# A change to a kernel

A Trainium2 kernel in raw Bass. Each change is traced through the code before it is run; then its result is given, and at the end why.

## The inputs

From the reference program:

~~~python
D_MODEL = 1024
BATCH = 1
SEQ = 512
DEPTH = 1
DEC_BATCH = 1
DEC_SEQ = 32
PAST_LEN = 512
CHUNK = 64
N_HEADS = 16
Q_LORA = 256
KV_LORA = 128
NOPE_DIM = 64
ROPE_DIM = 32
V_DIM = 64
QK_DIM = NOPE_DIM + ROPE_DIM
ROPE_THETA = 10000.0
Q_BLOCK = 128
LRU_WIDTH = D_MODEL
LRU_BLOCKS = 8
LRU_BLOCK_W = LRU_WIDTH // LRU_BLOCKS
LRU_CONV_W = 4
RG_C = 8.0
D_FF = 2816
FFN_CONV_W = 3
EPS = 1e-6
N_IN = Q_LORA + KV_LORA + ROPE_DIM + LRU_WIDTH + 2 * D_MODEL
IN_SPLITS = (Q_LORA,
             Q_LORA + KV_LORA,
             Q_LORA + KV_LORA + ROPE_DIM,
             Q_LORA + KV_LORA + ROPE_DIM + LRU_WIDTH,
             Q_LORA + KV_LORA + ROPE_DIM + LRU_WIDTH + D_MODEL)
kernel_name = 'hybrid_mla_rglru_convffn_stream_step'
~~~

The reference program's inputs, by name, type and shape:

~~~text
x_prompt: float32 [1, 512, 1024]
x_sample: float32 [1, 32, 1024]
cache_kv_latent: float32 [1, 1, 512, 128]
cache_k_rope: float32 [1, 1, 512, 32]
state_lru_h: float32 [1, 1, 1024]
state_lru_conv: float32 [1, 1, 3, 1024]
state_ffn_conv: float32 [1, 1, 2, 5632]
g_mix_norm: float32 [1, 1024]
w_in: float32 [1, 1024, 3488]
g_q_a: float32 [1, 256]
w_q_b: float32 [1, 256, 1536]
g_kv_a: float32 [1, 128]
w_kv_b: float32 [1, 128, 2048]
g_qn: float32 [1, 64]
g_qr: float32 [1, 32]
g_kn: float32 [1, 64]
g_kr: float32 [1, 32]
lru_conv_w: float32 [1, 4, 1024]
lru_conv_b: float32 [1, 1024]
w_rg: float32 [1, 8, 128, 128]
b_rg: float32 [1, 1024]
w_ig: float32 [1, 8, 128, 128]
b_ig: float32 [1, 1024]
lru_lambda: float32 [1, 1024]
w_out: float32 [1, 1024, 1024]
g_ffn_norm: float32 [1, 1024]
w_up: float32 [1, 1024, 5632]
ffn_conv_w: float32 [1, 3, 5632]
ffn_conv_b: float32 [1, 5632]
w_down: float32 [1, 2816, 1024]
~~~

## The kernel

This version passes the check below. Parts that the changes do not touch are left out, as marked.

~~~python
import numpy as np
import concourse.bass as bass
from concourse import mybir
from concourse.alu_op_type import AluOpType as ALU
F32 = mybir.dt.float32
F32R = mybir.dt.float32r
I32 = mybir.dt.int32
ACT = mybir.ActivationFunctionType
X = mybir.AxisListType.X
P = 128
D = 1024
KD = D // P
SEQ, DEC, PAST = 512, 32, 512
CHUNK = 64
NH, NOPE, ROPE, VD = 16, 64, 32, 64
QK = NOPE + ROPE
HR = ROPE // 2
QL, KVL = 256, 128
NQ = QL // P
FF = 2816
KF = FF // P
LAT = QL + KVL + ROPE
EPS = 1e-6
THETA = 10000.0
MASKED = -1e30
SCALE = QK ** -0.5
S0 = SEQ
T = S0 + DEC
HT = T // 2
PAD = 4
LEAD = 4
US = SEQ + PAD
TU = US + DEC
HU = TU // 2
NK = SEQ + PAST + DEC
NKT = NK // P + 1
LASTP = P - DEC
NT = SEQ // P
TOK = [(i * P, 0, P) for i in range(NT)] + [(S0, LASTP, DEC)]
NTT = len(TOK)
V_GMIX, V_CW, V_CB, V_BR, V_BI, V_LAM, V_H0, V_CS, V_GFF, V_GQA = 0, 8, 40, 48, 56, 64, 72, 80, 104, 112
V_N = V_GQA + NQ
# ... lines 43 to 49 stand in the diff
I_G = I_IN + NF
I_OUT = I_G + 12
I_UP = I_OUT + KD
I_DOWN = I_UP + NU
N_ITEMS = I_DOWN + 3 * KD
G_OUT = NF
G_UP = G_OUT + KD
G_DOWN = G_UP + NU
NP_ = NH // 2
EARLY = 6
def gate_of(item):
    return ("BA"[item % 2], 2 + (item - I_G) // 2)
def gate_count(kind, m):
    return 2 * m + (1 if (kind == "A") == (m < 2) else 2)
def fills(p):
    return [I_G + 2 * p, I_G + 2 * p + 1] if p < 5 else [I_G + 5 + p] if p < 7 else []
class Count:
    def __init__(self, sem):
        self.sem, self.n, self.term = sem, 0, 0
    def on(self, instruction, by=1):
        instruction.then_inc(self.sem, by)
        self.n += by
        return self.value()
    def value(self):
        return self.n + self.term if not isinstance(self.term, int) else self.n
class Loop:
    def __init__(self, eng, trips, counts):
        self.fori, self.trips, self.counts = eng.Fori(0, trips), trips, counts
    def __enter__(self):
# ... lines 79 to 88 left out
def layer(nc, i, c, o):
    from contextlib import ExitStack
    ctx = ExitStack()
    with ctx:
# ... lines 93 to 119 left out
        U = fixed("U", [P, KD, LEAD + TU])
# ... lines 121 to 130 left out
        xnh = fixed("xnh", [P, KD, T], F32R)
        xnl = fixed("xnl", [P, KD, T], F32R)
# ... lines 133 to 205 left out
        PS = ctx.enter_context(nc.psum_tensor("PS", [P, 8, 512], F32))
# ... lines 207 to 251 left out
        s_free = sem("product_evacuated")
        s_dve, s_act, s_pool = sem("dve_step"), sem("act_step"), sem("pool_step")
        s_vecT, s_vec = sem("vectors_transposed"), sem("vectors_ready")
        s_xTd, s_xTa = sem("x_transposed"), sem("xT_ready")
        s_xg, s_xgh, s_xgl = sem("x_scaled"), sem("x_tile_hi"), sem("x_tile_lo")
        s_ss, s_ms, s_rsg = sem("sums_of_squares"), sem("mean_squares"), sem("rsqrt_guess")
        s_rsn, s_rsb, s_rs = sem("x_rms_inverse"), sem("x_rms_spread"), sem("x_rms_ready")
        s_mask, s_mask1, s_cpre = sem("masks_in"), sem("second_masks_in"), sem("cleared_first")
# ... lines 260 to 264 left out
        s_lru, s_lrui, s_lrut, s_iu = sem("lru_gates"), sem("lru_gates_read"), sem("lru_tanh"), sem("lru_gated_input")
        s_a2, s_m2, s_mult, s_bt = sem("lru_a2"), sem("lru_m2"), sem("lru_mult"), sem("lru_b")
# ... lines 267 to 303 left out
        def _(sp):
# ... lines 305 to 335 left out
            def w_in_item(t):
                kind, n = FIRST[t - I_IN] if t < I_G else gate_of(t)
# ... lines 338 to 356 left out
            for t in range(I_IN, I_IN + 11):
# ... lines 358 to 367 left out
            for t in range(I_IN + 11, I_IN + 16):
# ... lines 369 to 374 left out
            for t in range(I_IN + 16, I_G + 5):
# ... lines 376 to 418 left out
        def _(pool):
# ... lines 420 to 450 left out
            def scale_rotation():
                pool.wait_ge(s_krr, 2)
                pool.wait_ge(s_gqr, 1)
                for half in range(2):
                    g = bc[:, KVL + NOPE + half * HR:KVL + NOPE + (half + 1) * HR]
                    g = g.unsqueeze(1).unsqueeze(1).to_broadcast([P, NTT, 2, HR])
                    step.on(nc.gpsimd.tensor_tensor(rope[:, :, :, half * HR:(half + 1) * HR], rope_in[:, :, :, :], g, ALU.mult))
                pool.wait_ge(s_pool, step.value())
            def sample_fold():
                pool.wait_ge(s_nn, NTT)
                nc.gpsimd.tensor_tensor(fold, ident[:, 0:R2], ident[:, R2:], ALU.add).then_inc(s_fold, 1)
            def rotate(q):
                qr = Qn[q % 2][:, :, :, NOPE:]
                q1, q2 = Qn[q % 2][:, :, :, NOPE:NOPE + HR], Qn[q % 2][:, :, :, NOPE + HR:]
                pool.wait_ge(s_qn, q + 1)
                for n in range(2):
                    by = rope[:, :, n, :].unsqueeze(2).to_broadcast([P, NTT, 2, ROPE])
                    step.on(nc.gpsimd.tensor_tensor(rot[:, n, :, :, :], qr, by, ALU.mult))
                pool.wait_ge(s_pool, step.value())
                nc.gpsimd.tensor_tensor(q1, rot[:, 0, :, :, 0:HR], rot[:, 1, :, :, HR:], ALU.subtract)
                nc.gpsimd.tensor_tensor(q2, rot[:, 1, :, :, 0:HR], rot[:, 0, :, :, HR:], ALU.add).then_inc(s_qr, 1)
            def mix(p):
                o_p, h_p = gate("A", p), U[:, p, LEAD:LEAD + T]
                pool.wait_ge(s_o, 3 * p + 3)
                pool.wait_ge(s_ri, p + 1)
                step.on(nc.gpsimd.tensor_tensor(o_p, o_p, sums[:, :], ALU.mult))
                pool.wait_ge(s_pool, step.value())
                pool.wait_ge(s_hb, p + 1)
# ... lines 479 to 485 stand in the diff
                pool.wait_ge(s_a2, n + 1)
                step.on(nc.gpsimd.memset(U[:, n, LEAD + US - 1:LEAD + US], 0.0))
                pool.wait_ge(s_bt, n + 1)
                nc.gpsimd.tensor_copy(uc(n)[:, US - 1:US], vec[:, V_H0 + n:V_H0 + n + 1]).then_inc(s_h0, 1)
            for n in range(4):
                conv_tail(n)
                pool.wait_ge(s_lrui, n + 1)
                lru_weights(n + 4)
            conv_tail(4)
            sample_starts(0)
            sample_starts(1)
            conv_tail(5)
            sample_starts(2)
            conv_tail(6)
            conv_tail(7)
            scale_rotation()
            rotate(0)
            sample_fold()
            for n in range(3, 6):
                sample_starts(n)
            for p in range(NP_):
                if p + 1 < NP_:
                    rotate(p + 1)
                if p == 0:
                    sample_starts(6)
                    sample_starts(7)
                if p:
                    mix(p - 1)
# ... lines 514 to 550 left out
        def _(act):
            step = Count(s_act)
            def link(ins):
                act.wait_ge(s_act, step.on(ins))
            def split_hi(t, slot, loaded, n=KD * P):
                act.wait_ge(s_w[slot % 4], loaded)
                if not isinstance(t, int) or t >= I_IN + 2:
                    act.wait_ge(s_used, t - 1)
                nc.scalar.activation(hi[:, slot % 2, 0:n], raw[:, slot % 4, 0:n], ACT.Copy).then_inc(s_hi, 1)
            def output_split_hi(r):
                t = I_OUT + r
                act.wait_ge(s_w[t % 4], 16 * (t // 4 + 1))
                nc.scalar.activation(out_hi[r - 2][:, :], raw[:, t % 4, :], ACT.Copy).then_inc(s_hi, 1)
            def rsqrt_guess(dst, src, sem_):
                link(nc.scalar.activation(dst, src, ACT.Ln))
                nc.scalar.activation(dst, dst, ACT.Exp, scale=-0.5).then_inc(sem_, 1)
            def x_hi(part):
                t, k0, k1 = XPARTS[part]
                act.wait_ge(s_xg, part + 1)
                nc.scalar.activation(x_tile(xnh, t, k0, k1), xg[:, t % 2, k0:k1, 0:TOK[t][2]], ACT.Copy).then_inc(s_xgh, 1)
            def x_kept(t):
                act.wait_ge(s_xTd, parts_of(t))
                nc.scalar.activation(x_tile(xT, t, 0, KD), x_columns(t, 0, KD), ACT.Copy).then_inc(s_xTa, 1)
            def latent_split_hi(q):
                act.wait_ge(s_w[q], 16)
                nc.scalar.activation(lw_hi[:, q, :], raw[:, q, 0:2 * LAT], ACT.Copy).then_inc(s_hi, 1)
            def squares(t):
                _, p0, _ = TOK[t]
                if t:
                    act.wait_ge(s_ss, t)
                nc.scalar.activation(junk[p0:, :], xnat[p0:, t, :], ACT.Square, accum_out=small[p0:, 2, t:t + 1]).then_inc(s_ss, 1)
            act.wait_ge(s_vecT, 1)
# ... lines 583 to 605 stand in the diff
            split_hi(I_IN + 1, I_IN + 1, 32)
            act.wait_ge(s_vecT, 2)
            nc.scalar.activation(vec[:, 8:V_ALL], PS[:, 2, 8:V_ALL], ACT.Copy).then_inc(s_vec, 1)
            act.wait_ge(s_vec, 2)
            nc.scalar.activation(la_s[:, :], vec[:, V_LAM:V_LAM + KD], ACT.Exp, scale=-1.0).then_inc(s_spe, 1)
            act.wait_ge(s_rsn, 1)
            for t in range(NTT):
                if t < NT:
                    act.wait_ge(s_latp, t + 1)
                else:
                    act.wait_ge(s_used, I_IN)
                nc.scalar.activation(nat[:, t, :], PS[:, 3 + t, 0:LAT], ACT.Copy, scale=small[:, 3, t:t + 1])
                nc.scalar.activation(junk2[:, t, :], PS[:, 3 + t, 0:QL], ACT.Square, scale=small[:, 3, t:t + 1],
                                     accum_out=small[:, 0, t:t + 1]).then_inc(s_nat, 1)
            def first_tap(g, n):
                u_n = U[:, n, :]
                act.wait_ge(s_free, g + 1)
                if n >= 6:
                    act.wait_ge(s_rec, n - 5)
                link(nc.scalar.activation(u_n[:, LEAD + US - 3:LEAD + US], vec[:, V_CS:V_CS + 24].rearrange("p (j m) -> p m j", j=3)[:, n, :],
                                          ACT.Copy))
                nc.scalar.activation(uc(n), u_n[:, 1:1 + TU], ACT.Identity, scale=vec[:, V_CW + n:V_CW + n + 1],
                                     bias=vec[:, V_CB + n:V_CB + n + 1]).then_inc(s_tap, 1)
            def lru_gates(n):
                u_n = U[:, n, LEAD:]
                act.wait_ge(s_lru, n + 1)
                act.wait_ge(s_tail, n + 1)
                step.on(nc.scalar.activation(halves(u_n), PS[:, 4:6, 0:HU], ACT.Sigmoid, bias=vec[:, V_BR + n:V_BR + n + 1]))
                if n >= 2:
                    act.wait_ge(s_iu, n - 1)
                nc.scalar.activation(halves(tmps[n % 2][:, :]), PS[:, 6:8, 0:HU], ACT.Sigmoid,
                                     bias=vec[:, V_BI + n:V_BI + n + 1]).then_inc(s_lrui, 1)
                act.wait_ge(s_act, step.value())
                if n == 0:
                    act.wait_ge(s_sp, 1)
                if n >= 6:
                    act.wait_ge(s_bt, n - 5)
                nc.scalar.activation(th(n), u_n, ACT.Tanh, scale=la_s[:, n:n + 1]).then_inc(s_lrut, 1)
            def lru_square(n, value):
# ... lines 645 to 649 left out
                nc.scalar.activation(a2[:, n % 3, :], U[:, n, LEAD:], ACT.Square).then_inc(s_a2, 1)
            def lru_exps(first, end):
                for n in range(first, end):
                    a_n = U[:, n, LEAD:]
                    act.wait_ge(s_lrut, n + 1)
                    step.on(nc.scalar.activation(a_n, a_n, ACT.Exp, scale=la_s[:, n:n + 1]))
                    if n > first:
                        lru_square(n - 1, step.value() - 1)
                lru_square(end - 1, step.value())
# ... lines 659 to 666 left out
            def last_states():
                act.wait_ge(s_rec, KD)
                blocks = slice(0, KD)
                ends = U[:, blocks, LEAD + TU - 72:].rearrange("p n (a b) -> p n a b", b=36)[:, :, :, 35]
                nc.scalar.activation(st[:, 0:2, blocks].rearrange("p a n -> p n a"), ends, ACT.Copy).then_inc(s_ends, 1)
            def lru_mults(first, end):
                for n in range(first, end):
                    act.wait_ge(s_m2, n + 1)
                    nc.scalar.activation(th(n), th(n), ACT.Sqrt, scale=-1.0).then_inc(s_mult, 1)
# ... lines 676 to 754 left out
            def mixed_hi(m):
# ... lines 756 to 758 left out
                nc.scalar.activation(mxh[:, m, :], U[:, m, LEAD:LEAD + T], ACT.Copy, scale=0.5).then_inc(s_mh, 1)
# ... lines 760 to 772 left out
            def attend(p):
                kq, following = p + 2 < NP_, p + 1 < NP_
                for n in range(9):
# ... lines 776 to 783 left out
                    if n == 0 and p == 0:
                        squares_queries(1)
                        act.wait_ge(s_free, 11)
                        gate_tanh(gate("A", 1))
                    if n == 1 and p == 0:
                        split_item(I_IN + 13)
                        act.wait_ge(s_free, 12)
                        gate_tanh(gate("B", 1))
# ... lines 792 to 799 left out
                        columns_left(p + 1, 3, 1)
                    if n == 5 and p < 7:
                        split_item(18 + 2 * p if p < 5 else 23 + p)
                    if p == 7 and n == 6:
                        output_split_hi(2)
                    if n == 4 and kq:
                        squares_keys(p + 2)
                    if p == 0 and n == 6:
                        last_states()
                    if n == 7:
                        head_sums(p, 0)
                        if kq:
                            squares_queries(p + 2)
                    if n == 6:
                        if p == 0:
                            value_ones(1)
                        if following:
                            evacuate_v(p + 1, 0, 1)
                            act.wait_ge(s_gf, 2 * (fills(p)[0] - I_G) + 2)
                            gate_tanh(gate(*gate_of(fills(p)[0])))
                    if p == 6 and n >= 6:
                        mixed_hi(n - 6)
                    if p == 7 and n < 3:
                        mixed_hi(3 + n)
                    if p == 7 and n == 8:
                        mixed_hi(6)
                if following:
                    evacuate_v(p + 1, 1, 0)
                    evacuate_v(p + 1, 2, 1)
# ... lines 829 to 836 stand in the diff
                split_item(I_IN + g + 2)
# ... lines 838 to 848 stand in the diff
                        evacuate_kq(0, 2 * (g - 6) + u, 4 + u)
# ... lines 850 to 862 stand in the diff
            for v in (0, 1, 3):
                columns_left(0, v, 4 + v)
            for u in range(3):
                evacuate_v(0, u, (0, 1, 7)[u])
            exps(0, 0)
            value_ones(0)
            squares_keys(1)
            for p in range(NP_):
                attend(p)
            output_split_hi(3)
            mixed_hi(7)
            for m in range(KD):
                if m:
                    act.wait_ge(s_ss2, m - 1)
                act.wait_ge(s_free, G_OUT + m + 1)
                nc.scalar.activation(x2h[:, m, :], xT[:, m, :], ACT.Copy, scale=vec[:, V_GFF + m:V_GFF + m + 1]).then_inc(s_xh, 1)
                t = I_OUT + m + (4 if m < 2 else 2)
                if m < 2 or m >= 4:
                    split_hi(t, t, loaded(t))
                nc.scalar.activation(sq2[:, m % 2, :], xT[:, m, :], ACT.Square).then_inc(s_x2q, 1)
            split_hi(I_UP + 2, 2, loaded(I_UP + 2))
            act.wait_ge(s_ms, 1)
            rsqrt_guess(rsT[:, :], nrm[:, 0, :], s_rsg)
            act.wait_ge(s_stT, 1)
            nc.scalar.activation(stT[0:64, :], PS[0:64, 7, 0:P], ACT.Copy).then_inc(s_stc, 1)
            def up_block(it, b):
                for r in range(4):
                    if b or r > 1:
                        split_hi(it * 4 + (I_UP + 4 * b + r + 2), r + 2, it * 16 + 16 * (10 + b + (r + 2) // 4))
# ... lines 892 to 925 left out
        def _(dve):
# ... lines 927 to 941 left out
                link(ts(y.bitcast(I32), v.bitcast(I32), -0.5, float(0x5F3759DF), ALU.mult, ALU.add))
                for _ in range(3):
                    newton(y, v, t)
            nc.vector.memset(ones[:, :], 1.0)
            nc.vector.memset(zero[:, :], 0.0)
            nc.vector.memset(small[0:LASTP, 2, NT:NTT], 1.0).then_inc(s_cpre, 1)
            def x_scaled(part):
                t, k0, k1 = XPARTS[part]
                n = TOK[t][2]
                dve.wait_ge(s_xTd, part + 1)
                gain = vec[:, V_GMIX + k0:V_GMIX + k1].unsqueeze(2).to_broadcast([P, k1 - k0, n])
                tt(xg[:, t % 2, k0:k1, 0:n], x_columns(t, k0, k1), gain, ALU.mult).then_inc(s_xg, 1)
            def x_lo(part):
                t, k0, k1 = XPARTS[part]
                dve.wait_ge(s_xgh, part + 1)
                tt(x_tile(xnl, t, k0, k1), xg[:, t % 2, k0:k1, 0:TOK[t][2]], x_tile(xnh, t, k0, k1).bitcast(F32),
                   ALU.subtract).then_inc(s_xgl, 1)
            def latent_split_lo(q):
                dve.wait_ge(s_hi, q + 1)
                tt(lw_lo[:, q, :], raw[:, q, 0:2 * LAT], lw_hi[:, q, :].bitcast(F32), ALU.subtract).then_inc(s_lo, 1)
            dve.wait_ge(s_vec, 1)
            x_scaled(0)
            x_lo(0)
            latent_split_lo(0)
            x_scaled(1)
            x_scaled(2)
            x_lo(1)
            x_lo(2)
            latent_split_lo(1)
# ... lines 971 to 978 stand in the diff
            x_lo(6)
            latent_split_lo(3)
            dve.wait_ge(s_ss, NTT)
            link(ts(small[:, 2, 0:NTT], small[:, 2, 0:NTT], 1.0 / D, EPS, ALU.mult, ALU.add))
            rsqrt(small[:, 3, 0:NTT], small[:, 2, 0:NTT], small[:, 3, 8:8 + NTT])
            for t in range(NTT):
                last = ts(dgx[:, t, :], ident[:, :], small[:, 3, t:t + 1], None, ALU.mult)
            last.then_inc(s_rsn, 1)
            split_lo(I_IN, I_IN)
            split_lo(I_IN + 1, I_IN + 1)
            dve.wait_ge(s_spe, 1)
            e, q, q2, acc, mxl_ = (small[:, 4 + n // 4, 8 * (n % 4):8 * (n % 4) + 8] for n in range(5))
            lam = vec[:, V_LAM:V_LAM + KD]
            link(nc.vector.reciprocal(q, la_s[:, :]))
            link(tt(e, la_s[:, :], q, ALU.min))
            link(ts(q, e, 2.0, None, ALU.add))
            link(nc.vector.reciprocal(q2, q))
            link(tt(q, e, q2, ALU.mult))
            link(tt(q2, q, q, ALU.mult))
            link(ts(acc, q2, 1.0 / 19, 1.0 / 17, ALU.mult, ALU.add))
            for d in (15, 13, 11, 9, 7, 5, 3, 1):
                link(tt(acc, acc, q2, ALU.mult))
                link(ts(acc, acc, 1.0 / d, None, ALU.add))
            link(tt(acc, acc, q, ALU.mult))
            link(ts(mxl_, lam, -1.0, 0.0, ALU.mult, ALU.max))
            link(stt(acc, acc, 2.0, mxl_, ALU.mult, ALU.add))
            ts(la_s[:, :], acc, -8.0, None, ALU.mult).then_inc(s_sp, 1)
            dve.wait_ge(s_rsb, 1)
            nc.vector.tensor_copy(rsT[:, 0:SEQ], PS[:, 0, :])
            nc.vector.tensor_copy(rsT[:, S0:], PS[:, 1, 0:DEC]).then_inc(s_rs, 1)
            nc.vector.memset(U[:, :, LEAD + SEQ:LEAD + US], 0.0)
            nc.vector.memset(U[:, :, 0:LEAD], 0.0).then_inc(s_dve, 1)
# ... lines 1011 to 1024 left out
            def conv(n):
                u_n, c_n = U[:, n, :], uc(n)
                w = [vec[:, V_CW + 8 * j + n:V_CW + 8 * j + n + 1] for j in range(4)]
                dve.wait_ge(s_tap, n + 1)
                for j in (1, 2):
                    link(stt(c_n, u_n[:, 1 + j:1 + j + TU], w[j], c_n, ALU.mult, ALU.add))
                stt(c_n, u_n[:, 4:4 + TU], w[3], c_n, ALU.mult, ALU.add).then_inc(s_uc, 1)
            def lru_m2(n):
                dve.wait_ge(s_a2, n + 1)
                stt(th(n), a2[:, n % 3, :], 1.0, th(n), ALU.add, ALU.mult).then_inc(s_m2, 1)
            def recurrence(n):
                a_n = U[:, n, LEAD:]
                dve.wait_ge(s_h0, n + 1)
                nc.vector.tensor_tensor_scan(a_n, a_n, uc(n), 0.0, ALU.mult, ALU.add).then_inc(s_rec, 1)
            def lru_input(n):
                dve.wait_ge(s_mult, n + 1)
                dve.wait_ge(s_iu, n + 1)
                tt(uc(n), th(n), uc(n), ALU.mult).then_inc(s_bt, 1)
            def gated_input(n):
                dve.wait_ge(s_lrui, n + 1)
                tt(uc(n), tmps[n % 2][:, :], uc(n), ALU.mult).then_inc(s_iu, 1)
# ... lines 1046 to 1111 left out
            def gate_half(item, j):
                kind, m = gate_of(item)
                if j == 0:
                    dve.wait_ge(s_gp, item - I_G + 1)
                    if kind == "A" and m >= 3:
# ... lines 1117 to 1121 left out
            def gated_values(p, h):
                g_p = gate("A", p)[rows(h), 0:SEQ]
                dve.wait_ge(s_gt, gate_count("A", p))
                dve.wait_ge(s_pv, 9 * p + 4 * (h + 1))
                stt(g_p, g_p, 1.0, values_bank(h)[rows(h), :], ALU.add, ALU.mult).then_inc(s_o, 1)
            def gated_sample(p):
                dve.wait_ge(s_sv, p + 1)
                for h in range(2):
                    bank = PS[:, 6 + p % 2, SEQ - R2 + h * DEC:SEQ - R2 + (h + 1) * DEC]
                    g_p = gate("A", p)[rows(h), S0:]
# ... lines 1132 to 1134 left out
            def gated_recurrence(p):
                h_p, g_p = U[:, p, LEAD:], gate("B", p)
                dve.wait_ge(s_ends, 1)
                dve.wait_ge(s_gt, gate_count("B", p))
# ... lines 1139 to 1147 left out
            def mixed_lo(m):
                dve.wait_ge(s_mh, m + 1)
                stt(mxl[:, m, :], U[:, m, LEAD:LEAD + T], 0.5, mxh[:, m, :].bitcast(F32), ALU.mult, ALU.subtract).then_inc(s_ml, 1)
            def attend(p):
                kq, following = p + 2 < NP_, p + 1 < NP_
                gate_items = fills(p)
                for n in range(9):
# ... lines 1155 to 1172 left out
                    if n == 3:
# ... lines 1174 to 1178 left out
                        else:
                            lru_input(6)
                            lru_input(7)
                        if kq:
                            gate_half(gate_items[0], 0)
                    if n == 4:
# ... lines 1185 to 1187 left out
                        else:
                            recurrence(6)
                            recurrence(7)
# ... lines 1191 to 1194 left out
                    if n == 4 and p == 0:
                        split_item(I_IN + 13)
# ... lines 1197 to 1214 left out
                        mixed_lo(3 + n)
                    if p == 7 and n == 8:
                        mixed_lo(6)
                gated_values(p, 1)
            def evacuate_padded(dst, bank):
                tt(dst[:, 0:SEQ], joined(bank)[:, 0:SEQ], rsT[:, 0:SEQ], ALU.mult)
                tt(dst[:, US:TU], joined(bank)[:, S0:], rsT[:, S0:], ALU.mult).then_inc(s_free, 1)
            def evacuate_first(g):
                kind, n = FIRST[g]
                dve.wait_ge(s_used, I_IN + g + 1)
                if kind == "U":
                    evacuate_padded(U[:, n, LEAD:], 2 * (g % 2))
                else:
                    tt(gate(kind, n), pair(g), rsT[:, :], ALU.mult).then_inc(s_free, 1)
            dve.wait_ge(s_nat, NTT)
            link(tt(lsq[:, :, :], nat[:, :, QL:], nat[:, :, QL:], ALU.mult))
            nc.vector.tensor_reduce(small[:, 0, NTT:2 * NTT], lsq[:, :, 0:KVL], X, ALU.add)
            link(nc.vector.tensor_reduce(small[:, 0, 2 * NTT:3 * NTT], lsq[:, :, KVL:], X, ALU.add))
            latent_norms()
            for g in range(9):
                kind, n = FIRST[g]
                evacuate_first(g)
                if g == 0:
                    split_item(I_IN + 2)
                    for t in range(NTT):
                        latent_tile(t)
                    past_columns()
                if g == 2:
                    latent_columns(2)
# ... lines 1244 to 1294 stand in the diff
            split_item(I_IN + 12)
            key_sums(1)
            for p in range(NP_):
                attend(p)
            gated_sample(7)
            sums_inverse(7, 0)
            output_split_lo(2)
            sums_inverse(7, 1)
            dve.wait_ge(s_ri, NP_)
            o_p, h_p = gate("A", 7), U[:, 7, LEAD:LEAD + T]
            dve.wait_ge(s_o, 3 * NP_)
            link(tt(o_p, o_p, sums[:, :], ALU.mult))
            dve.wait_ge(s_hb, NP_)
            tt(h_p, h_p, o_p, ALU.add).then_inc(s_mix, 1)
            mixed_lo(7)
            output_split_lo(3)
            for m in range(KD):
                x_m = xT[:, m, :]
                dve.wait_ge(s_used, I_OUT + m + 1)
                tt(halves(x_m), up_pair(m % 4), halves(x_m), ALU.add).then_inc(s_free, 1)
                dve.wait_ge(s_xh, m + 1)
                stt(x2l[:, m, :], x_m, vec[:, V_GFF + m:V_GFF + m + 1], x2h[:, m, :].bitcast(F32), ALU.mult, ALU.subtract).then_inc(s_xl, 1)
                t = I_OUT + m + (4 if m < 2 else 2)
                if m < 2 or m >= 4:
                    split_lo(t, t)
            nc.vector.memset(upx[:, :, 0:LEAD], 0.0)
            nc.vector.memset(upx[:, :, LEAD + SEQ:LEAD + US], 0.0)
            dve.wait_ge(s_x2t, 1)
            ts(halves(nrm[:, 0, :]), PS[:, 4:6, 0:HT], 1.0 / D, EPS, ALU.mult, ALU.add).then_inc(s_ms, 1)
# ... lines 1324 to 1326 left out
            def up_block(it, b):
                carried = vec[:, F_S:F_S + 2 * NU].rearrange("p (s m) -> p m s", s=2)
                out_ = st2[:, :, :].rearrange("p (a b) m -> p m a b", a=2)
                for r in range(4):
# ... lines 1331 to 1340 left out
                    dve.wait_ge(s_free, it * 4 + (G_UP + 4 * b + r + 1))
# ... lines 1342 to 1355 left out
            for m in range(KD):
# ... lines 1357 to 1362 left out
                if m == KD - 1:
                    for j in range(2):
                        dve.wait_ge(s_used, I_DOWN + 3 * (m + 1) + j)
                        cols = slice(j * HT, (j + 1) * HT)
                        tt(yT[:, m % 2, cols], PS[:, 2 * (m % 2) + j, 0:HT], xT[:, m, cols], ALU.add).then_inc(s_free, 1)
                    break
                dve.wait_ge(s_used, I_DOWN + 3 * (m + 1))
                tt(yT[:, m % 2, :], pair(m), xT[:, m, :], ALU.add).then_inc(s_free, 1)
# ... lines 1371 to 1375 left out
        def _(pe):
            mm = nc.tensor.matmul
            def product(x_h, x_l, rank, items, ready=None, midway=None, at_k=KD - 1):
                total = items[-1][2] + items[-1][3]
                for t, slot, k0, nk in items:
                    pe.wait_ge(s_lo, t + 1)
                    for k in range(nk):
                        if midway is not None and k == at_k:
                            midway()
                        if ready is not None:
                            pe.wait_ge(ready[0], ready[1] + k0 + k + 1)
                        cols = slice(k * P, (k + 1) * P)
                        for w, x, first in ((hi, x_h, True), (hi, x_l, False), (lo, x_h, False)):
                            for j in range(2):
                                last = mm(joined_half(2 * rank, j), w[:, slot % 2, cols], x[:, k0 + k, j * HT:(j + 1) * HT],
                                          start=(k0 + k == 0 and first), stop=(k0 + k == total - 1 and w is lo))
                    last.then_inc(s_used, 1)
            def x_transpose(part):
                t, k0, k1 = XPARTS[part]
                _, p0, n = TOK[t]
                pe.wait_ge(s_xt[part], 16)
                if t >= 2:
                    pe.wait_ge(s_xg, parts_of(t - 2))
                    pe.wait_ge(s_xTa, t - 1)
                for k in range(k0, k1):
                    last = nc.tensor.transpose(x_columns(t, k, k + 1)[:, 0], xnat[p0:, t, k * P:(k + 1) * P], ident[p0:, p0:])
                last.then_inc(s_xTd, 1)
            def keep_clock(bank, count):
                for _ in range(count):
                    mm(PS[:, bank, 0:P], ident[:, :], ident[:, :], start=True, stop=True)
# ... lines 1406 to 1411 left out
            def latent_product(t, q):
                w0 = TOK[t][0] - TOK[t][1]
                if t in (3, 4):
                    pe.wait_ge(s_xg, parts_of(3))
                    pe.wait_ge(s_xTa, 4)
                for kk in range(2):
                    k = 2 * q + kk
                    pe.wait_ge(s_xgl, part_with(t, k) + 1)
                    pe.wait_ge(s_hi, q + 1)
                    cols = slice(kk * LAT, (kk + 1) * LAT)
                    for w, x in ((lw_hi, xnh), (lw_hi, xnl), (lw_lo, xnh)):
                        if w is lw_lo:
                            pe.wait_ge(s_lo, q + 1)
                        last = mm(PS[:, 3 + t, 0:LAT], x[:, k, w0:w0 + P], w[:, q, cols],
                                  start=(k == 0 and w is lw_hi and x is xnh), stop=(k == KD - 1 and w is lw_lo))
                if t == NT:
                    last.then_inc(s_used, 1)
                elif q == 3:
                    last.then_inc(s_latp, 1)
            def x_rms_spread():
                pe.wait_ge(s_rsn, 1)
                for t, (c0, p0, n) in enumerate(TOK):
                    dst = PS[:, 0, c0:c0 + n] if t < NT else PS[:, 1, 0:n]
                    last = mm(dst, ones[:, :], dgx[:, t, p0:p0 + n], start=True, stop=True)
                last.then_inc(s_rsb, 1)
            pe.wait_ge(s_ident, 16)
            pe.wait_ge(s_gain, 16)
            nc.tensor.transpose(PS[:, 2, 0:8], vrows[0:8, 0, :], ident[0:8, 0:8]).then_inc(s_vecT, 1)
            keep_clock(5, 3)
            x_transpose(0)
            keep_clock(5, 3)
            x_transpose(1)
            latent_product(0, 0)
            x_transpose(2)
# ... lines 1446 to 1460 stand in the diff
            for t in range(4):
                latent_product(t, 3)
            latent_product(4, 0)
            latent_product(4, 1)
            x_rms_spread()
            latent_product(4, 2)
            latent_product(4, 3)
            def products(it, g0, i0, x_h, x_l):
                for r in range(4):
                    pe.wait_ge(s_free, it * 4 + (g0 + r - 1))
                    product(x_h, x_l, r % 2, [(it * 4 + (i0 + r), r, 0, KD)])
            def lru(n):
                pe.wait_ge(s_lw[n % 4], 32 * (n // 4) + 32)
                pe.wait_ge(s_uc, n + 1)
                if n:
                    pe.wait_ge(s_lrui, n)
                for a in range(2):
                    for j in range(2):
                        last = mm(PS[:, 4 + 2 * a + j, 0:HU], lruw[:, n % 4, a, :], uc(n)[:, j * HU:(j + 1) * HU], start=True, stop=True)
                last.then_inc(s_lru, 1)
            def past_transposes():
                pe.wait_ge(s_state, 32)
                pe.wait_ge(s_nat, 3)
                for t in range(PAST // P):
                    last = nc.tensor.transpose(PS[:, 4, t * P:(t + 1) * P], past[:, t, 0:P], ident[:, :])
                last.then_inc(s_lt, 1)
                for t in range(PAST // P):
                    last = nc.tensor.transpose(PS[0:QK, 5, t * P:(t + 1) * P], past[:, t, KVL + ROPE - QK:], ident[:, :])
                last.then_inc(s_lt, 1)
# ... lines 1490 to 1538 left out
            def gate_half(item, j):
                pe.wait_ge(s_lo, item + 1)
                for k in range(KD):
                    cols = slice(k * P, (k + 1) * P)
                    for w, x, first in ((hi, xnh, True), (hi, xnl, False), (lo, xnh, False)):
# ... lines 1544 to 1621 left out
            def attend(p):
# ... lines 1623 to 1667 left out
                        gate_half(first, 1)
                    if following and n == 5:
                        for v in (2, 3):
                            if kq:
                                pe.wait_ge(s_gf, 2 * (first - I_G) + v - 1)
                            else:
                                pe.wait_ge(s_trf, 4 * (p + 1) + v - 1)
                                pe.wait_ge(s_tra, 3 * (p + 1) + v - 1)
                            transpose_kq(p + 1, v, v % 2)
                    if following and n == 6:
                        pe.wait_ge(s_trf, 4 * (p + 1) + 3)
                        transpose_kq(p + 1, 4, 0)
                        pe.wait_ge(s_tra, 3 * (p + 1) + 3)
                        values_in(p + 1, 0, 1)
                    if second and n == 7:
                        pe.wait_ge(s_trf, 4 * (p + 1) + 4)
                        gate_half(second, 0)
                    if second and n == 8:
                        pe.wait_ge(s_vf, 3 * (p + 1) + 1)
                        gate_half(second, 1)
                if following:
                    for u in (1, 2):
                        if second:
                            pe.wait_ge(s_gf, 2 * (second - I_G) + u)
                        elif u == 1:
                            pe.wait_ge(s_trf, 4 * (p + 1) + 4)
                        else:
                            pe.wait_ge(s_vf, 3 * (p + 1) + 1)
                        values_in(p + 1, u, (u + 1) % 2)
# ... lines 1697 to 1703 stand in the diff
            pe.wait_ge(s_rs, 1)
            pe.wait_ge(s_vec, 2)
            for g, (kind, n) in enumerate(FIRST):
                if g == 1:
                    pe.wait_ge(s_nat, 1)
                if g >= 2:
# ... lines 1710 to 1716 stand in the diff
                    pe.wait_ge(s_nat, NTT)
                    pe.wait_ge(s_nn, NTT)
                    pe.wait_ge(s_krr, 2)
                    pe.wait_ge(s_lte, 2)
                    for t in range(NT):
                        latent_transposes(t)
                if g == 3:
                    pe.wait_ge(s_free, 3)
                    latent_transposes(NT)
                    pe.wait_ge(s_lte, 4)
# ... lines 1727 to 1734 stand in the diff
            for v in range(4):
                pe.wait_ge(s_kqf, 7 + v)
                transpose_kq(0, v, 4 + v)
# ... lines 1738 to 1747 stand in the diff
            pe.wait_ge(s_mask, 16 * 4)
            keep_clock(2, 2)
            scores(0, 0)
            scores(0, 1)
            for p in range(NP_):
                attend(p)
            for r in range(3):
                if r == 1:
                    pe.wait_ge(s_e, 9 * NP_)
                if r:
                    pe.wait_ge(s_o, 3 * NP_ - 3 + r)
                    pe.wait_ge(s_sum, 2 * NP_ - 2 + r)
                pe.wait_ge(s_lo, I_OUT + r + 1)
                output_product(r, 0 if r else EARLY, KD - 1 if r else KD - 1 - EARLY)
                if r == 0:
                    sample_values(NP_ - 1)
            for r in range(3):
                output_product(r, KD - 1, 1).then_inc(s_used, 1)
            for r in range(3, KD):
                if r == 3:
                    pe.wait_ge(s_o, 3 * NP_)
                else:
                    pe.wait_ge(s_free, G_OUT + r - 3)
                pe.wait_ge(s_lo, I_OUT + r + 1)
                output_product(r, 0, KD).then_inc(s_used, 1)
            def x2_sums():
                pe.wait_ge(s_ss2, KD)
                nc.tensor.transpose(PS[0:64, 7, 0:P], st[:, :, :].rearrange("p a b -> p (a b)"), ident[:, :]).then_inc(s_stT, 1)
                for j in range(2):
                    last = mm(PS[:, 4 + j, 0:HT], ones[:, :], x2ss[:, j * HT:(j + 1) * HT], start=True, stop=True)
                last.then_inc(s_x2t, 1)
            for r in range(4):
                pe.wait_ge(s_free, G_UP + r - 3)
# ... lines 1781 to 1784 left out
                product(x2h, x2l, r, [(I_UP + r, r, 0, KD)], (s_xl, 0) if r == 0 else None, x2_sums if r == 0 else None)
            with pe.Fori(1, NU // 4) as it:
                for r in range(4):
                    pe.wait_ge(s_free, it * 4 + (G_UP + r - 3))
                    product(x2h, x2l, r, [(it * 4 + (I_UP + r), r, 0, KD)])
            def y_transpose(m):
                s = m % 2
                pe.wait_ge(s_free, G_DOWN + m + 1)
# ... lines 1793 to 1814 left out
            def last_y(m):
                s = m % 2
                pe.wait_ge(s_yn, 2 * m - 2)
                for part in range(2):
                    pe.wait_ge(s_free, G_DOWN + m + 1 + part)
# ... lines 1820 to 1823 left out
            for m in range(KD):
                items = [(I_DOWN + 3 * m + q, 3 * m + q, KD * q, min(KD, KF - KD * q)) for q in range(3)]
                pe.wait_ge(s_free, G_DOWN + (m - 3 if m < 2 else m - 1))
# ... lines 1827 to 1830 left out
                product(hh, hl, m % 2, items, (s_hl, 0) if m == 0 else None)
# ... lines 1832 to 1878 left out
~~~

## The check

Each version is built for the chip and then run in the instruction-level simulator with its race detector on. The run must end, and the outputs must be finite and agree with the reference within bounds. A version can fail by a data race, a semaphore race, a deadlock, NaN or inf, wrong values, a read of memory that it has not written, or a refusal by the build. The simulator fills memory that was never written with NaN and refuses most reads of bytes that still belong to an earlier tile.

## Change 1, to the kernel above

~~~diff
--- before.py
+++ after.py
@@ -43,7 +43,7 @@
 F_W, F_B, F_S = V_N, V_N + 3 * 44, V_N + 4 * 44
 NU = 2 * KF
 V_ALL = V_N + 6 * NU
-FIRST = [("A", 0), ("B", 0)] + [("U", n) for n in range(KD)] + [("A", 1), ("B", 1)]
+FIRST = [("A", 0)] + [("U", n) for n in range(KD)] + [("B", 0), ("A", 1), ("B", 1)]
 NF = len(FIRST)
 COLUMNS = {"U": LAT, "A": LAT + D, "B": LAT + 2 * D}
 I_LAT, I_IN = 0, 4
@@ -479,7 +479,7 @@
                 nc.gpsimd.tensor_tensor(h_p, h_p, o_p, ALU.add).then_inc(s_mix, 1)
             pool.wait_ge(s_lout, 64)
             def conv_tail(n):
-                pool.wait_ge(s_free, n + 3)
+                pool.wait_ge(s_free, n + 2)
                 tail = U[:, n, LEAD + TU - 72:].rearrange("p (a b) -> p a b", b=36)[:, :, 33:36]
                 nc.gpsimd.tensor_copy(st[:, 2:8, n].rearrange("p (a b) -> p a b", a=2), tail).then_inc(s_tail, 1)
             def sample_starts(n):
@@ -583,23 +583,23 @@
             nc.scalar.activation(vec[:, 0:8], PS[:, 2, 0:8], ACT.Copy).then_inc(s_vec, 1)
             x_hi(0)
             latent_split_hi(0)
+            x_kept(0)
             x_hi(1)
             x_hi(2)
             latent_split_hi(1)
+            x_kept(1)
             x_hi(3)
-            x_kept(0)
-            x_kept(1)
             x_hi(4)
             latent_split_hi(2)
-            act.wait_ge(s_cpre, 1)
-            squares(0)
             x_kept(2)
             x_hi(5)
-            squares(1)
             x_kept(3)
             x_hi(6)
             x_kept(4)
             latent_split_hi(3)
+            act.wait_ge(s_cpre, 1)
+            squares(0)
+            squares(1)
             for t in range(2, NTT):
                 squares(t)
             split_hi(I_IN, I_IN, 32)
@@ -829,8 +829,12 @@
                 head_sums(p, 1)
                 sample_parts(p)
             for g, (kind, n) in enumerate(FIRST[:10]):
+                if g == 3:
+                    lru_gates(0)
                 if kind == "U":
                     first_tap(g, n)
+                if g == 3:
+                    lru_gates(1)
                 if g == 2:
                     latent_columns(0)
                     latent_columns(1)
@@ -838,11 +842,11 @@
                 if kind != "U":
                     act.wait_ge(s_free, g + 1)
                     gate_tanh(gate(kind, n))
-                if g >= 3:
-                    lru_gates(g - 3)
+                if g >= 4:
+                    lru_gates(g - 2)
+                if g == 4:
+                    lru_exps(0, 3)
                 if g == 5:
-                    lru_exps(0, 3)
-                if g == 6:
                     lru_mults(0, 3)
                 if 6 <= g < 9:
                     for u in range(2):
@@ -850,13 +854,10 @@
                 if g == 8:
                     squares_keys(0)
                     squares_queries(0)
-                if g == 9:
-                    lru_exps(3, 6)
-            lru_gates(7)
-            lru_exps(6, 8)
+            lru_exps(3, 8)
+            lru_mults(3, 8)
             for u in range(4):
                 evacuate_kq(1, u, 4 + u)
-            lru_mults(3, 8)
             for u in range(4, 6):
                 evacuate_kq(1, u, u - 4)
             split_item(I_IN + 12)
@@ -971,8 +972,8 @@
             x_scaled(3)
             x_lo(3)
             x_scaled(4)
+            latent_split_lo(2)
             x_lo(4)
-            latent_split_lo(2)
             x_scaled(5)
             x_lo(5)
             x_scaled(6)
@@ -1244,51 +1245,50 @@
                     latent_columns(3)
                 if g == 3:
                     latent_columns(4)
-                if g >= 4:
-                    gated_input(g - 4)
+                if g == 4:
+                    gated_input(0)
                 if kind == "U":
                     conv(n)
-                if g == 6:
+                if g >= 4:
+                    gated_input(g - 3)
+                if g == 5:
                     for q in range(3):
                         lru_m2(q)
                 if g:
                     split_item(I_IN + g + 2)
-                if g == 7:
+                if g == 6:
                     lru_input(0)
                     lru_input(1)
                     recurrence(0)
-                if g == 8:
+                if g == 7:
                     lru_input(2)
                     recurrence(1)
                     recurrence(2)
+                if g == 8:
                     key_sums(0)
             evacuate_first(9)
-            gated_input(5)
-            conv(7)
+            gated_input(6)
             split_item(I_IN + 11)
             query_sums(0)
+            gated_input(7)
             inverse_roots(0)
-            for q in range(3, 6):
-                lru_m2(q)
             normalise_keys(0)
             normalise_queries(0)
-            gated_input(6)
+            lru_m2(3)
             evacuate_first(10)
-            gated_input(7)
-            lru_m2(6)
-            lru_m2(7)
-            lru_input(3)
+            for q in range(4, 8):
+                lru_m2(q)
+            for q in range(3, 6):
+                lru_input(q)
+            recurrence(3)
+            recurrence(4)
             evacuate_first(11)
-            lru_input(4)
-            lru_input(5)
-            recurrence(3)
             dve.wait_ge(s_rope4, 16)
             dve.wait_ge(s_m2, KD)
             columns(0, 0, 4)
             columns(0, 1, 5)
             columns(0, 2, 6)
             columns(0, 4, 3)
-            recurrence(4)
             row_max(0, 0)
             row_max(0, 1)
             recurrence(5)
@@ -1446,15 +1446,16 @@
             x_transpose(3)
             keep_clock(5, 4)
             latent_product(1, 0)
+            x_transpose(4)
             latent_product(0, 1)
             latent_product(1, 1)
-            x_transpose(4)
             latent_product(0, 2)
+            x_transpose(5)
             latent_product(1, 2)
-            for q in range(3):
-                latent_product(2, q)
-            x_transpose(5)
+            latent_product(2, 0)
             x_transpose(6)
+            latent_product(2, 1)
+            latent_product(2, 2)
             for q in range(3):
                 latent_product(3, q)
             vectors_transpose()
@@ -1697,7 +1698,7 @@
                 values(p, 8)
             def early_keys(g):
                 def units():
-                    pe.wait_ge(s_lrui, min(g - 3, KD))
+                    pe.wait_ge(s_lrui, min(g - 2, KD))
                     for u in range(4) if g == NF - 1 else (2 * (g - 7), 2 * (g - 7) + 1):
                         keys_queries(int(g == NF - 1), u, 4 + u if g == NF - 1 else 4 + u % 2)
                 return units if 7 <= g < 10 or g == NF - 1 else None
@@ -1710,7 +1711,7 @@
                     pe.wait_ge(s_free, g - 1)
                 if g == 4:
                     pe.wait_ge(s_lte, 5)
-                product(xnh, xnl, g % 2, [(I_IN + g, I_IN + g, 0, KD)], None, early_keys(g), 5)
+                product(xnh, xnl, g % 2, [(I_IN + g, I_IN + g, 0, KD)], None, (lambda: lru(1)) if g == 4 else early_keys(g), 4 if g == 4 else 5)
                 if g == 0:
                     past_transposes()
                 if g == 2:
@@ -1727,8 +1728,10 @@
                     pe.wait_ge(s_lta, 2)
                 if 7 <= g < 10:
                     pe.wait_ge(s_kqf, 2 * (g - 6))
-                if 3 <= g < 11:
-                    lru(g - 3)
+                if g == 3:
+                    lru(0)
+                if 4 <= g < 10:
+                    lru(g - 2)
             pe.wait_ge(s_free, 11)
             for u in (4, 5):
                 keys_queries(1, u, u - 4)
@@ -1738,10 +1741,8 @@
             pe.wait_ge(s_free, NF)
             transpose_kq(0, 4, 3)
             for u in range(2):
-                keep_clock(2, 2)
                 pe.wait_ge(s_kqf, 11 + u)
                 values_in(0, u, u)
-            keep_clock(2, 4)
             pe.wait_ge(s_tra, 3)
             values_in(0, 2, 7)
             pe.wait_ge(s_rope4, 16)
~~~

### Trace

**Step 1. The hunks.**
- `FIRST`: B0 moves from g=1 to g=9, so U n becomes g=n+1. Touches weight columns, evacuation targets and `s_free` numbering.
- `conv_tail`: `s_free` wait n+3 becomes n+2.
- ACT prologue: `x_kept` earlier, `squares(0)`, `squares(1)` later (`s_xTa`, `s_ss`).
- ACT loop: `lru_gates(0)`, `(1)` at g=3, then `g-2`; exps at g=4, mults at g=5; `lru_exps(3,8)` and `lru_mults(3,8)` after the loop, before `evacuate_kq(1,..)`.
- DVE prologue: `latent_split_lo(2)` before `x_lo(4)`. DVE loop and tail: gated inputs, m2, inputs and recurrences move.
- PE prologue: transposes 4, 5, 6 earlier. PE loop: `lru(1)` inside product 4, then `lru(g-2)`; `early_keys` waits `g-2`. Two `keep_clock` lines go (bank 2).

**Step 2. Does the numbering follow `FIRST`?** `w_in_item` and `evacuate_first` both index `FIRST`, so weights and destination agree. U n is evacuated at g=n+1, raising `s_free` to n+2, which is what `conv_tail` now awaits; `first_tap` uses g+1, the same number. Tanh order stays A0, B0, A1, B1, so `gate_count` gives 1, 2, 3, 4. `attend(0)` still awaits 11 and 12 for A1 and B1. The tail columns are 513..515 and 549..551 of U; `first_tap` writes 517..519, so they do not overlap.

**Step 3. PE and ACT prologue: a cycle?** The x_hi/x_kept order suggests parts 0–3 are tiles 0 and 1, then parts 4, 5, 6 are tiles 2, 3, 4; `XPARTS` itself is left out. `x_kept(0)` needs only the tile 0 transposes, which carry no t>=2 wait. `latent_product(0,0)` needs `x_hi(0)` and `latent_split_hi(0)`, both ahead of `x_kept(0)`. `x_transpose(4)` awaits `s_xTa` 1, given by `x_kept(0)`. `latent_product(0,2)` awaits `s_hi` 3 and `s_lo` 3; ACT reaches that split after `x_hi(4)`, DVE after `x_scaled(4)`, and transpose 4 precedes both. `x_transpose(5)` awaits `s_xTa` 2; `x_transpose(6)` awaits 3, and `x_kept(2)` stands before `x_hi(5)`. `latent_product(3,·)` awaits `s_xTa` 4, from `x_kept(3)`, needing only transpose 5. The chain advances.

**Step 4. Prologue overwrites.** `x_scaled(4)` reuses `xg` slot 0 after `x_lo` 0–3, each of which awaited its `s_xgh`. `x_scaled(6)` follows `x_lo(4)`, which is still ahead of `x_scaled(5)`. The reused transpose columns remain guarded by `s_xg` and `s_xTa`. Open latent groups sit in separate banks 3+t. Transposes 5 and 6 formerly ran with groups 0, 1 and 2 open as well, so their columns avoid those banks. `squares` still awaits `s_cpre`, and DVE awaits `s_ss` NTT.

**Step 5. Loop g=1 to 3: can `lru_gates(0)` before `first_tap(3,2)` block?** `conv(0)` runs at DVE g=1, `conv(1)` at g=2. At g=3 PE runs product 3 (split at g=1), the latent waits, then `lru(0)` with `s_uc` 1. None needs ACT's g=3 work: the ACT `latent_columns(0)`, `(1)` are at g=2. `lru_gates(0)` therefore completes, then the tap.

`lru_gates(1)` awaits `s_lru` 2, from inside product 4. That product needs `s_lo` for I_IN+4 (DVE g=2), `s_free` 3, `s_lte` 5 (`latent_columns(4)`, before `conv(2)`), `s_uc` 2 and `s_lrui` 1. All precede ACT's stop. `s_tail` 2 needs `s_free` 3 and the pool past `s_lrui` 1. No cycle.

**Step 6. `lru(1)` midway: bank or accumulation conflict?** Product 4 is rank 0; `joined_half(0, j)` accumulates in the pair later evacuated as bank 0, while `lru` writes 4–7 with `start=True`. The Trainium skill's PSUM page confines the flag clear to the bank and quadrants written, so the product's partial sums survive. Gate 0's reads are closed by `pe.wait_ge(s_lrui, n)`. `last` in `lru` is local to it, so product 4's `s_used` increment stays on its own matmul.

**Step 7. g=4 and g=5.** `lru_gates(2)` awaits `s_iu` 1: `gated_input(0)` stands before `conv(3)`. `lru(2)` needs `s_uc` 3, from DVE g=3. Exps 0–2 then have `s_lrut` 3. At g=5 gates(3) needs `s_iu` 2 (`gated_input(1)`, g=4); DVE runs `conv(4)`, `gated_input(2)`, m2 0–2; mults follow. `conv(4)` awaits only the tap, which ACT issues first.

**Step 8. g=6 to 8.** At g=6 `lru_input(0)` has `s_mult` and `s_iu`; `recurrence(0)` awaits `s_h0` 1, for which the pool has passed `conv_tail(4)` (`s_free` 6). `first_tap(7,6)` gets `s_rec` 1. At g=7 `recurrence(1)` and `(2)` need `s_h0` 3; the pool's `conv_tail(5)` needs `s_free` 7, already given, and `sample_starts(2)` needs `s_bt` 3 from `lru_input(2)`. `first_tap(8,7)` gets `s_rec` 2. `lru_gates(6)` and `(7)` find `s_bt` 1 and 2 and `s_iu` 5 and 6.

**Step 9. Key products against LRU banks.** At end g=6 PE issues `lru(4)`. Product 7's keys await `s_lrui` 5, so gate 4's read is finished. Before `lru(5)` PE awaits `s_kqf` 2, and ACT evacuates those at g=6. At g=9 the wait is 7, after `lru(6)`. Product 11 awaits min(9,8)=8, covering `lru(7)`. The new offset matches the one-step-earlier schedule.

**Step 10. Tail.** After the loop ACT runs exps 3–7. The wait protecting `a2[:, n%3]` sits in left-out lines of `lru_square`. If square 6 awaits m2(3), DVE supplies it: `lru_m2(3)` awaits only square 3, and what precedes it on DVE uses squares from ACT g=8 and `s_lrui` 8. `evacuate_first(10)` needs product 10, split at g=8, with `s_free` 9. Square 7 would need m2(4), which follows square 4. Mults 3–7 then get `s_m2` 8.

`recurrence(3)` and `(4)` need pool `sample_starts(3)`, `(4)`, behind `rotate(0)`; `s_qn` 1 comes from `normalise_queries(0)`, earlier on DVE. `lru_input` 3–5 supplies `s_bt` 6. Product 11 needs no later DVE work: its slice is split, `s_free` 10 is given, and the keys in banks 4–7 are evacuated by ACT after mults.

**Step 11. Early writes of shared storage?** `uc(1)` is now written at `s_free` 3 instead of 4, `uc(0)` at 2. Their allocation is left out, so no overlap is shown. Reuse within the rings is closed by `s_rec` n-5 for `uc` and `s_bt` n-5 for `th`; `tmps` by `s_iu` n-1. Removed clock matmuls carry no increment; the `s_kqf` and `s_tra` waits beside them stay.

**Step 12. Weighing.** No printed chain closes a cycle, no count mismatches, and bank reuse is waited for. The riskiest new access is `lru(1)` writing banks 4–7 midway through product 4, closed by `pe.wait_ge(s_lrui, n)` and `s_uc` 2. The remaining doubt is the hidden `a2` guard and hidden aliasing. The forecast is a pass.

Verdict before the run: it passes the check (chance of passing: 80 in 100).

### Result

The version failed with a data race.

~~~text
PsumBankConflict: PSUM bank conflict (core 0): DVE READ(PS) and the earlier Activation READ(PS) both use PSUM bank 1, partitions 0-31, and nothing orders them: the earlier instruction is Activation instruction #4 and engine DVE is only synchronized with Activation instructions through #3.
Prior Instruction I-758 : ACT Activation wait:S[x_transposed]>=2 out=[dt.float32@xT_59_set:[[4352, 128], [544, 8], [1, 128]]] in=[dt.float32@PS_set:[[4096, 128], [1, 1024]], 0, 1, 0] func=ActivationFunctionType.Copy  update:S[xT_ready]++1
Current Instruction I-2106 : DVE TensorTensor wait:S[x_transposed]>=2 out=[dt.float32@xg_109_set+512:[[2048, 128], [1, 512]]] in=[dt.float32@PS_set+512:[[4096, 128], [1, 512]], dt.float32@vec_55_set+4:[[378, 128], [1, 4], [0, 128]]] op=AluOpType.mult  update:S[x_scaled]++1
~~~

## Trying a fix

The message sets DVE I-2106, `x_scaled(1)`, waiting only for `s_xTd` 2, against Activation I-758, `x_kept(0)`, Activation instruction #4. The copy reads 1024 columns, banks 0 and 1; the multiply reads 512 columns from offset 512, bank 1. Both may start after transpose 1, and two engines may not share a bank and quadrant, even for reads. Before the change `x_hi(1)` stood ahead of `x_kept(0)`; its wait for `s_xg` 2 ordered the copy after that multiply. Moving `x_kept(0)` ahead of `x_hi(1)` removed this. `x_kept(1)` ahead of `x_hi(3)` likely makes the same slip with `x_scaled(3)`, tile 1's second part. Each copy must follow its tile's last `x_hi`. Swapping the two pairs reuses existing waits and keeps `x_kept(0)` early.

~~~diff
--- before.py
+++ after.py
@@ -584,10 +584,10 @@
             x_hi(0)
             latent_split_hi(0)
+            x_hi(1)
             x_kept(0)
-            x_hi(1)
             x_hi(2)
             latent_split_hi(1)
+            x_hi(3)
             x_kept(1)
-            x_hi(3)
             x_hi(4)
             latent_split_hi(2)
~~~

The waits for `s_xg` 2 and 4 in `x_hi(1)` and `x_hi(3)` now put each copy after both multiplies of its tile. No count changes. `x_transpose(4)` and `x_transpose(5)` still get `s_xTa` 1 and 2, because parts 1 and 3 are transposed before either, so no cycle arises. Tiles 2 to 4 already follow this order. The remaining risk is a fault in the rearranged loop or tail, in left-out lines, that this early stop hid. Chance of passing: 77 in 100.

The patched version passed the check.

The pass confirms the repaired version in the simulator; it was not run on a chip. The patch cures the fault with real orderings. `x_kept(0)` still stands earlier than before the change, while `x_kept(1)` is back between `x_hi(3)` and `x_hi(4)`. The second swap rests on the left-out `XPARTS`, and no run tested it alone. "Each copy must follow its tile's last `x_hi`" is too strong: the `s_xg` wait alone would do.

## Why change 1 failed

The rule is in the message and on the Trainium skill's PSUM page: two engines in one bank and quadrant at once collide, read against read included. On a chip overlapping reads raise `PSUM_COLLISION` and mostly return wrong data. Whether these two overlap there was not run.

Before the change `x_hi(3)` stood ahead of both kept copies; its `act.wait_ge(s_xg, part + 1)` awaited 4, so DVE had finished the multiplies of both tiles.

The trace in hindsight. Step 3 looked at the moved copies only for a cycle: "`x_kept(0)` needs only the tile 0 transposes, which carry no t>=2 wait." That missing dependence is the fault, yet it was taken as harmless. Step 4 then asked about overwrites only: "The reused transpose columns remain guarded by `s_xg` and `s_xTa`." Those waits hold back the next PE write; they do not separate the DVE and ScalarE reads of one tile. Step 12's "bank reuse is waited for" is too broad for the same reason. Step 12 also named `lru(1)` as the riskiest new access and left doubt only for hidden lines, while the fault lay in the prologue copies.

The printed code was enough to suspect this pair, although `XPARTS` is left out. Step 3 had itself inferred that parts 0 to 3 are tiles 0 and 1. `x_kept` reads `x_columns(t, 0, KD)` and `x_scaled` reads part of the same columns. In the failing version the waits passed before `x_kept(0)` reach only `s_xg` 1, and before `x_kept(1)` only `s_xg` 3.

To carry over. When a PSUM access is moved on one engine, find the wait that orders it, one way or the other, against every access by another engine to the same bank and quadrant; two reads need an order as well.
